# A change to a kernel

A Trainium2 kernel in raw Bass. Each change is traced through the code before it is run; then its result is given, and at the end why.

## The inputs

From the reference program:

~~~python
D_MODEL = 1024
BATCH = 1
SEQ = 256
DEPTH = 2
CTX_LEN = 256
GRID_W = 64
GLA_HEADS = 4
GLA_KEY = D_MODEL // 2
GLA_VAL = D_MODEL
GLA_DK = GLA_KEY // GLA_HEADS
GLA_DV = GLA_VAL // GLA_HEADS
GLA_GATE_RANK = 16
GLA_TAU = 16.0
GLA_CHUNK = 64
MLA_HEADS = D_MODEL // 128
MLA_Q_RANK = 3 * D_MODEL // 8
MLA_KV_RANK = D_MODEL // 4
MLA_NOPE = 128
MLA_ROPE = 64
MLA_V = 128
MLA_SCALE = (MLA_NOPE + MLA_ROPE) ** -0.5
ROPE_F = MLA_ROPE // 4
ROPE_BASE = 10000.0
Q_BLOCK = 128
CONV_CH = D_MODEL
CONV_WIDTH = 31
D_FF = 128 * ((8 * D_MODEL // 3 + 127) // 128)
FFN_CONV_WIDTH = 3
DN_ALPHA = (2.0 * DEPTH) ** 0.25
DN_BETA = (8.0 * DEPTH) ** -0.25
NORM_EPS = 1e-6
IN_SPLITS = (GLA_KEY, GLA_KEY, GLA_VAL, GLA_VAL, GLA_GATE_RANK, GLA_GATE_RANK,
             MLA_Q_RANK, MLA_KV_RANK, MLA_ROPE, 2 * CONV_CH, 3 * D_MODEL)
N_IN = sum(IN_SPLITS)
N_MIXERS = 4
HEAD_DIM = 64
N_HEADS = D_MODEL // HEAD_DIM
ROT_DIM = HEAD_DIM // 4
ROPE_THETA = 500000.0
N_HEADS_DIL = 8
def setup_inputs(seed=0):
    out = dict(first_inputs(seed))
    for name, value in second_inputs(seed + 1).items():
        if name != "x":
            out[name + "_2"] = value
    return out
def setup_inputs(seed=0):
    import zlib
    import numpy as np
    out = dict(_drawn_inputs(seed))
    spreads = {}
    factors = {'ctx': 7.696,
     'c_ctx': 4.781,
     'b_ada': 5.178,
     'b_in': 8.0,
     'gla_wa_f': 8.0,
     'gla_ba_f': 8.0,
     'gla_wa_b': 8.0,
     'gla_ba_b': 8.0,
     'gla_norm_g': 8.0,
     'mla_q_norm': 8.0,
     'mla_kv_norm': 8.0,
     'mla_wuq': 8.0,
     'mla_wukv': 3.214,
     'mla_wo': 2.933,
     'conv_db': 8.0,
     'conv_ln_g': 8.0,
     'conv_ln_b': 8.0,
     'ffn_db': 8.0,
     'g_ple_2': 7.563}
    for name, (base, spread) in spreads.items():
        noise = np.random.default_rng([zlib.crc32(name.encode()), seed]).standard_normal(out[name].shape)
        drawn = base * np.exp(spread * noise) if base else spread * noise
        out[name] = __import__('jax').numpy.asarray(drawn.astype(out[name].dtype))
    for name, factor in factors.items():
        out[name] = (out[name] * factor).astype(out[name].dtype)
    return out
~~~

## The kernel

This version passes the check below. Parts that the changes do not touch are left out, as marked.

~~~python
import math
from contextlib import ExitStack
import numpy as np
import concourse.bass as bass
from concourse import mybir
F32 = mybir.dt.float32
F32R = mybir.dt.float32r
U8 = mybir.dt.uint8
I32 = mybir.dt.int32
ALU = mybir.AluOpType
ACT = mybir.ActivationFunctionType
AX = mybir.AxisListType.X
P = 128
D = 1024
KD = D // P
SEQ = 256
CTX = 256
BANKS = 8
RING = 3
CHUNK = 2048
HEADS = 4
DK, DV = 128, 256
TAU = 16.0
MH = 8
MLA_SCALE = (128 + 64) ** -0.5
TAPS = 31
HALF = TAPS // 2
FF1 = 2816
FT1 = FF1 // P
FF2 = 4096
# ... lines 31 to 35 left out
C_Q, C_K, C_V, C_R, C_GR, C_CQ, C_CKV, C_KR, C_CA, C_CG, C_BG = (
    0, 512, 1024, 2048, 3072, 3104, 3488, 3744, 3808, 4832, 5856)
def shape_constants():
    i = np.arange(P)
    cols, at = ([], []), {}
    def add(name, m, late=0):
# ... lines 42 to 47 left out
    for r in range(P):
        half = (r // 16) % 2
        rot[r + 16 if half == 0 else r - 16, r] = -1.0 if half == 0 else 1.0
    add("rot_axial", rot)
    part = np.zeros((P, P))
# ... lines 53 to 58 left out
    tok = np.arange(SEQ)
# ... lines 60 to 73 left out
    for qt in range(2):
        parts = []
# ... lines 76 to 84 left out
def vector_rows(a):
    def rows(ap):
# ... lines 87 to 90 left out
        for name, c0, n in (("bq", C_Q, 512), ("bk", C_K, 512), ("br", C_R, 1024), ("bcq", C_CQ, 384),
                            ("bckv", C_CKV, 256), ("bca", C_CA, 1024), ("bcg", C_CG, 1024),
                            ("bbg", C_BG, 3072)):
# ... lines 94 to 106 left out
class Plan:
    def __init__(self):
        self.signals = 0
        self.tile_at, self.chunk_at, self.loads = [], [], []
        self.first, self.count, self.chunk0 = {}, {}, {}
        self.units, self.unit_at, self.split_after = [], {}, {}
    def tiles(self, name, n):
        self.first[name], self.count[name] = len(self.tile_at), n
# ... lines 115 to 127 stand in the diff
                self.signals += 1
                self.tile_at.append(self.signals)
            if not ends:
                self.signals += 1
            self.chunk_at.append(self.signals)
        self.count[name] = len(self.tile_at) - self.first[name]
    def last(self, name):
        return self.first[name] + self.count[name] - 1
def build(nc, a, consts, late_consts, masks, const_at, out):
    W = a
# ... lines 138 to 149 left out
    rows = vector_rows(a)
# ... lines 151 to 158 left out
    NG = (r0 + P - 1) // P
    X, AH, AL, WH, WL, b_at = area(
# ... lines 161 to 164 left out
    RAW, CN, MK, VEC, MOD, CT, SC, GR, ST, TA, td_at = area(
# ... lines 166 to 168 left out
    TD, t_at = area(td_at, ("tmp_dve", [P, 4, 512]))
    TC, _ = area(t_at, ("tmp_conv", [P, 4, 512]))
    UP, s_at = area(t_at, ("ffn_up", [P, 4, 2, SEQ + 2]))
    WA, BV, _ = area(t_at, ("gate_w", [P, 1024]), ("v_bias", [P, D]))
    SS, _ = area(t_at, ("gla_state", [P, 2, 4, DV]))
    PB, PT, _ = area(t_at, ("probs", [P, 2, 512]), ("probs_t", [P, 2, 512]))
    VS, _ = area(b_at, ("vector_rows", [P, NG, P]))
    AR, _ = area(s_at, ("mod_rows", [P, 2, 6 * D]))
    XT, _ = area(g_at, ("token_rows", [P, 4, D]))
    V, _ = area(g_at, ("gla_v", [P, 4, D]))
    Q, K, CF, CB, AT, E, _ = area(
        s_at, ("gla_q", [P, 4, 512]), ("gla_k", [P, 4, 512]), ("gla_cf", [P, 4, 512]), ("gla_cb", [P, 4, 512]),
        ("gla_att", [P, 2, 4, SEQ]), ("gla_e", [P, 2, 4, SEQ]))
    KT, _ = area(s_at + 4 * 8192, ("gla_kt", [P, 2, 2, 512]))
    HP, CV, _ = area(s_at, ("conv_in", [P, KD, 2, SEQ + 2 * HALF]), ("conv_out", [P, KD, 512]))
    QN, KN, KR, VM, _ = area(s_at, ("mla_qn", [P, MH, 512]), ("mla_kn", [P, MH, 512]), ("mla_kr", [P, 512]),
                             ("mla_v", [P, 4, D]))
    QR = [TA[:, 0, :], TA[:, 1, :], TD[:, 2, :], TD[:, 3, :]]
    CQ, _ = area(s_at, ("latents", [P, 5, 512]))
    CQS, _ = area(s_at + KD * 2048, ("latent_squares", [P, 5, 512]))
    SQB, _ = area(b_at, ("squares_b", [P, KD, 512]))
    SQG, _ = area(g_at, ("squares_g", [P, KD, 512]))
    H2, _ = area(s_at, ("ffn_h", [P, FT1, 512]))
    QK, V2, C2, PTK, P2, CS, SN, _ = area(
        s_at, ("b2_qk", [P, 24, SEQ]), ("b2_v", [P, 2, 1536]), ("late_consts", [P, late_consts.shape[1]]),
        ("ple_t", [P, 2, SEQ]), ("ple_rows", [P, 2, SEQ]), ("b2_cos", [P, SEQ]), ("b2_sin", [P, SEQ]))
    HF, _ = area(s_at, ("ff_h", [P, FT2, SEQ]))
    Y, SQ2, _ = area(g_at, ("b2_y", [P, KD, SEQ]), ("b2_sq", [P, KD, SEQ]))
    PW, _ = area(b_at + KD * 1024, ("ple_add", [P, KD, SEQ]))
    B2, _ = area(b_at, ("b2_operand", [P, KD, SEQ]))
    PD, PDT, _ = area(t_at, ("dil_probs", [P, 1, 768]), ("dil_probs_t", [P, 1, 768]))
    PS = nc.alloc_psum_tensor("banks", [P, BANKS, 512], F32)
    def cn(name, n0=0, n=None):
        late, c0, w = const_at[name]
        return (C2 if late else CN)[:, c0 + n0:c0 + (w if n is None else n0 + n)]
    def vec(name, m=0, n=1):
        return VEC[:, where[name] + m:where[name] + m + n]
    pl = Plan()
# ... lines 207 to 220 stand in the diff
        ch = []
        for m in range(KD):
            for k0 in range(0, kt, per):
                ch.append(([((0, per, P), view[:, k0:k0 + per, m * P:(m + 1) * P])], int(k0 + per == kt)))
        pl.gemm(name, ch)
    def branch_phase(name, wo, win, c0):
        ch = []
# ... lines 228 to 231 left out
    def units(tag, n, s_tiles, t_tiles):
# ... lines 233 to 240 left out
    pl.tiles("vec", (NG + 3) // 4)
# ... lines 242 to 244 left out
    for l in range(2):
        win = W["w_in"][l]
        cols_phase(f"gr{l}", win, C_GR, P)
# ... lines 248 to 254 stand in the diff
            pl.tiles(f"ga{l}.{c0}", 4 + 4 * len(LEVELS))
            pl.tiles(f"go{l}.{c0}", 4)
            pl.tiles(f"gs{l}.{c0}", 4)
# ... lines 258 to 264 stand in the diff
        branch_phase(f"co{l}", W["conv_wo"][l], win, C_BG + 2 * D)
        cols_phase(f"cq{l}", win, C_CQ, 384)
        cols_phase(f"ckv{l}", win, C_CKV, 256)
        kr = win.rearrange("(t p) n -> p t n", p=P)[:, :, C_KR:C_KR + 64]
# ... lines 269 to 279 left out
        for c0 in sets[l]:
            units(f"m{l}.{c0}", 2 * MH, lambda u: 1, lambda u: 1)
        branch_phase(f"mo{l}", W["mla_wo"][l], win, C_BG + D)
        cols_phase(f"wout{l}", W["w_out"][l], 0, D, False)
        pl.tiles(f"ln1_{l}", 2)
# ... lines 285 to 298 stand in the diff
                    pl.tiles(f"sz{h + 1}", 1)
                pl.tiles(f"sc{h}", 1)
                if h % 2:
                    pl.tiles(f"so{h // 2}", 1)
            cols_phase("b2out0", W["w_out_sb_2"][0], 0, D, False)
# ... lines 304 to 324 stand in the diff
    ring_in = [nc.alloc_semaphore(f"ring_in{s}") for s in range(RING)]
    events = {}
    def ev(name):
        if name not in events:
            events[name] = nc.alloc_semaphore(name)
        return events[name]
    def done(t):
        return pe_done, pl.tile_at[t]
    def freed(t):
        return bank_free[t % BANKS], t // BANKS + 1
    def free(t):
        return bank_free[t % BANKS], 1
    def bank(t, n0=0, n1=512):
        return PS[:, t % BANKS, n0:n1]
    def slot(n):
        return RAW[:, n % RING, :]
    def part(n, spec):
        w = slot(n)
        if spec[0] == "half":
            return w[:, 0:KD * P].rearrange("p (t n) -> p t n", n=P)[:, :, 64 * spec[1]:64 * spec[1] + 64]
        if spec[0] == "uq":
            return w[:, 0:3 * 384].rearrange("p (t n) -> p t n", n=384)[:, :, P * spec[1]:P * spec[1] + P]
        if spec[0] == "uqr":
            return w[:, 0:3 * 384].rearrange("p (t n) -> p t n", n=384)[:, :, 256 + 64 * spec[1]:320 + 64 * spec[1]]
        if spec[0] == "ukv":
            return w[:, 1024 * spec[1]:1024 * spec[1] + 1024].rearrange("p (h c) -> p h c", c=P)
        _, kt, n = spec
        return w[:, 0:kt * n].rearrange("p (t n) -> p t n", n=n)
    ring_count, per_slot = [], [0] * RING
    for n, loads in enumerate(pl.loads):
# ... lines 355 to 358 left out
    def segs(l):
        return range(2 if l == 0 else 1)
    F, N = pl.first, pl.count
    SRC = dict(rows)
    n_rows = sum(2 if g[0][:3] == "bkr" else 1 for g in groups)
# ... lines 364 to 373 stand in the diff
                sp.dma_start(TD.rearrange("p a n -> p (a n)")[:, 0:masks.shape[1]], masks).then_inc(ev("masks_in"), 16)
                for t in range(2):
                    sp.dma_start(XT[:, t, :], a["x"][0, t * P:(t + 1) * P, :]).then_inc(ev("tokens_in"), 16)
                    sp.dma_start(XT[:, 2 + t, :], a["ctx"][0, t * P:(t + 1) * P, :]).then_inc(ev("tokens_in"), 16)
            for l in range(2):
                if n == pl.chunk0[f"gr{l}"]:
                    if l:
                        sp.wait_ge(*done(pl.last("down0")))
                    sp.wait_ge(ev("zeroed"), l + 1)
                    sp.dma_start(WA[0:16, 0:512], a["gla_wa_f"][l]).then_inc(ev("gate_w_in"), 16)
                    sp.dma_start(WA[16:32, 512:1024], a["gla_wa_b"][l]).then_inc(ev("gate_w_in"), 16)
                    sp.dma_start(BV[:, :], a["b_in"][l, C_V:C_V + D].partition_broadcast(P))\
                        .then_inc(ev("v_bias_in"), 16)
            if n == pl.chunk0["sqk"] + RING:
                sp.wait_ge(*done(pl.last("ln2_1")))
                sp.dma_start(C2[:, :], late_consts).then_inc(ev("late_in"), 16)
                sp.dma_start(CS[:, :].bitcast(I32), a["positions_2"][0].partition_broadcast(P))\
                    .then_inc(ev("late_in"), 16)
            for l in range(2):
                if n == (pl.chunk0["sqk"] + RING if l == 0 else pl.chunk0["ffin1"]):
                    if l:
                        sp.wait_ge(*done(F["pt0"]))
                    for t in range(2):
                        sp.dma_start(P2[:, t, :], a["p_2"][l, 0, t * P:(t + 1) * P, :]).then_inc(ev("ple_in"), 16)
        for n, loads in enumerate(pl.loads):
# ... lines 399 to 405 stand in the diff
                sp.dma_start(part(n, spec), src).then_inc(ring_in[n % RING], 16)
        for t in range(2):
            for h in range(2):
                sp.wait_ge(*freed(F["xout"] + 2 * t + h))
# ... lines 410 to 420 stand in the diff
        pool.memset(WA[0:32, :], 0.0).then_inc(ev("zeroed"), 1)
        pool.wait_ge(ev("rows_zeroed"), 1)
        for name, did, k, r in groups:
            w = SRC[name].shape[1]
            for rep in range(2 if name[:3] == "bkr" else 1):
# ... lines 426 to 438 stand in the diff
            if t >= BANKS:
# ... lines 440 to 461 stand in the diff
                parts(t, n, ready)
                ready = None
        def cols(name, kt, opnd, n, ready=None):
            c, t, seen = pl.chunk0[name], F[name], 0
            while t <= pl.last(name):
# ... lines 467 to 469 left out
                for j in range(tiles):
                    start_tile(t)
                    for k in range(kt):
                        if ready and not seen:
                            ready(k)
                        mm = pe.matmul(bank(t, 0, n), w[:, k, j * P:(j + 1) * P], opnd[:, k, 0:n],
                                       start=k == 0, stop=k == kt - 1)
                    mm.then_inc(pe_done, 1)
                    seen = 1
# ... lines 479 to 486 stand in the diff
                start_tile(t)
                for k in range(kt):
# ... lines 489 to 496 left out
                    if k % per == per - 1:
                        mm.then_inc(pe_done, 1)
# ... lines 499 to 562 left out
        for l in range(2):
# ... lines 564 to 569 left out
            mm.then_inc(pe_done, 1)
        e_step = 0
        for l in range(2):
# ... lines 573 to 576 left out
            for m in range(8):
                start_tile(F[f"z{l}"] + m)
                pe.matmul(bank(F[f"z{l}"] + m), WA[0:32, m * P:(m + 1) * P], GR[0:32, :],
                          start=True, stop=True).then_inc(pe_done, 1)
# ... lines 581 to 583 left out
            pe.wait_ge(ev("state_keys"), 2 * (l + 1))
# ... lines 585 to 592 stand in the diff
                for hp in range(2):
# ... lines 594 to 600 left out
                    mm.then_inc(pe_done, 1)
# ... lines 602 to 741 left out
            last = pl.last(f"m{l}.0.v15")
# ... lines 743 to 750 left out
        for l in range(2):
# ... lines 752 to 791 left out
            else:
# ... lines 793 to 831 left out
                last = F["d.v15"]
# ... lines 833 to 847 left out
            for m in range(KD):
# ... lines 849 to 851 left out
                mm.then_inc(pe_done, 1)
# ... lines 853 to 863 left out
    def e_parts(d, s):
        return E[:, d, :, :].rearrange("p h (n w) -> p h n w", w=2 * s)
    def halves(d, s):
        return (slice(s, 2 * s), slice(0, s)) if d == 0 else (slice(0, s), slice(s, 2 * s))
    a_stages = ["m0", "f0", "m1", "f1", "s0", "t0", "u0", "s1", "t1", "u1"]
    a_before = [None, "mo0", "up0", "mo1", "up1", "sv", "ffin0", "pg0", "dv", "ffin1"]
    @block.scalar
    def _(act):
        def op(dst, src, f, inc, **kw):
            act.activation(dst, src, f, **kw).then_inc(*inc)
        n_own, n_root = [0], [0]
        def own(dst, src, f, **kw):
            n_own[0] += 1
            act.activation(dst, src, f, **kw).then_inc(ev("act_chain"), 1)
            act.wait_ge(ev("act_chain"), n_own[0])
# ... lines 879 to 882 left out
        n_split = [0]
# ... lines 884 to 894 stand in the diff
                split(n_split[0])
            if n_split[0] == u + 1 < len(pl.units) and pl.units[u + 1][1] < pl.units[u][1] + RING:
                split(u + 1)
# ... lines 898 to 907 stand in the diff
                n_opnd[0] += 1
                act.wait_ge(ev("a_full"), n_opnd[0])
                op(AH[:, m, 0:n], TD[:, m % 2, 0:n], ACT.Copy, (ev("a_hi"), 1))
        n_opnd = [0]
# ... lines 912 to 958 left out
        for l in range(2):
# ... lines 960 to 1025 left out
            for i in range(2 * KD):
                t, half, m = F[f"conv{l}"] + i, i // 2 % 2, i // 4 * 2 + i % 2
# ... lines 1028 to 1068 left out
            for i in range(12):
# ... lines 1070 to 1072 left out
                dst = QN[:, 2 * hp + j, 0:n] if j < 2 else QR[hp][:, 0:n]
                op(dst, bank(t, 0, n), ACT.Copy, free(t))
            for i in range(16):
                t = F[f"ukv{l}"] + i
                act.wait_ge(*done(t))
                dst = KN[:, i, :] if i < 8 else VM[:, (i - 8) // 2, i % 2 * 512:i % 2 * 512 + 512]
# ... lines 1079 to 1098 left out
            residual(f"wout{l}", l, 2, n, SQB, pl.last(f"mo{l}"))
            scaled(l, "l1g", "l1b", n)
# ... lines 1101 to 1119 stand in the diff
        def post(name, before):
            for m in range(KD):
# ... lines 1122 to 1129 left out
        for l in range(2):
            for m in range(KD):
                if l == 0:
                    act.wait_ge(ev("x_ready"), 3 * KD + m + 1)
                    if m == 0:
                        act.wait_ge(*done(pl.last("ln2_1")))
                        act.wait_ge(*freed(pl.last("ln2_1")))
# ... lines 1137 to 1142 left out
            if l == 0:
                operand(SEQ)
                for i in range(16):
                    t = F["sqk"] + i
                    product(t)
                    op(QK[:, i, :], bank(t, 0, SEQ), ACT.Copy, free(t))
                    ahead(t)
# ... lines 1150 to 1157 stand in the diff
                        t = F[f"sz{h}"]
                        act.wait_ge(*done(t))
# ... lines 1160 to 1171 left out
            else:
# ... lines 1173 to 1179 left out
                act.activation(SN[:, :], SN[:, :], ACT.Sin).then_inc(ev("tables"), 1)
                act.activation(CS[:, :], CS[:, :], ACT.Sin).then_inc(ev("tables"), 1)
# ... lines 1182 to 1189 stand in the diff
                    act.wait_ge(ev("dil_max"), u + 1)
                    if u:
# ... lines 1192 to 1247 left out
    def _(dve):
        n_own = [0]
        def own(ins):
            n_own[0] += 1
            ins.then_inc(ev("dve_chain"), 1)
            dve.wait_ge(ev("dve_chain"), n_own[0])
        tt, stt, ts = dve.tensor_tensor, dve.scalar_tensor_tensor, dve.tensor_scalar
# ... lines 1255 to 1269 left out
        def low(m, w, k):
            n_low[0] += 1
            dve.wait_ge(ev("a_hi"), n_low[0])
            if m == 0 and a_before[k]:
                dve.wait_ge(*done(pl.last(a_before[k])))
            tt(AL[:, m, 0:w], TD[:, m % 2, 0:w], AH[:, m, 0:w].bitcast(F32), ALU.subtract)\
# ... lines 1276 to 1281 stand in the diff
            dve.wait_ge(ev("deviation"), n_root[0])
            own(dve.reciprocal(x, x))
        def rms(t, n, width, dst):
            dve.wait_ge(*done(t))
            ts(dst, bank(t, 0, n), 1.0 / width, None, ALU.mult).then_inc(*free(t))
            dve.wait_ge(*freed(t))
            root(dst)
        def moments(t, n):
            mean, rs = TD[:, 2, 0:n], TD[:, 3, 0:n]
            dve.wait_ge(*done(t))
            ts(mean, bank(t, 0, n), 1.0 / D, None, ALU.mult).then_inc(*free(t))
# ... lines 1293 to 1295 left out
            stt(rs, bank(t + 1, 0, n), 1.0 / D, TD[:, 1, 0:n], ALU.mult, ALU.subtract).then_inc(*free(t + 1))
            dve.wait_ge(*freed(t + 1))
            root(rs)
        def merge(name, n, first, fill=lambda: None):
            for m in range(KD):
# ... lines 1301 to 1303 left out
                dst = G if first else TD
# ... lines 1305 to 1349 left out
        for l in range(2):
# ... lines 1351 to 1356 left out
            for m in range(8):
# ... lines 1358 to 1372 left out
                else:
# ... lines 1374 to 1377 left out
                    ts(cum[:, SEQ:512], cum[:, SEQ:512], TD[:, 1, 1:2], None, ALU.add).then_inc(*free(t))
                    dve.wait_ge(*freed(t))
            dve.wait_ge(*freed(F[f"z{l}"] + 7))
            for m in range(4):
                t = F[f"k{l}"] + m
                dve.wait_ge(*done(t))
                ts(K[:, m, :], bank(t), vec(f"bk{l}", m), None, ALU.add).then_inc(*free(t))
            for m in range(4):
                t = F[f"q{l}"] + m
# ... lines 1387 to 1398 stand in the diff
            for d in range(2):
                st_n[0] += 1
                dve.wait_ge(ev("state_exp"), st_n[0])
                tt(E[:, d, :, :], E[:, d, :, :], K[:, :, SEQ:512], ALU.mult).then_inc(ev("state_keys"), 1)
            for c0 in sets[l]:
# ... lines 1404 to 1409 left out
                def diff(i):
# ... lines 1411 to 1413 left out
                    elif c0 == sets[l][0]:
                        dve.wait_ge(*done(F[f"kt{l}"] + 3))
                    else:
                        dve.wait_ge(*done(F[f"ga{l}.{sets[l][0]}"] + N[f"ga{l}.{c0}"] - 1))
                    cum = gla_parts(CF if d == 0 else CB, s, c0)
                    mid = cum[:, :, :, s - 1:s] if d == 0 else cum[:, :, :, s:s + 1]
# ... lines 1420 to 1454 left out
                if c0 == 0:
                    for d in range(2):
                        dve.wait_ge(ev("end_exp"), 2 * l + d + 1)
                        tt(E[:, d, :, :], E[:, d, :, :], Q[:, :, 0:SEQ], ALU.mult).then_inc(ev("decayed"), 1)
# ... lines 1459 to 1462 left out
            ns = len(segs(l))
            dve.wait_ge(*done(pl.last(f"go{l}.0")))
            dve.memset(HP[:, :, 0:ns, 0:HALF], 0.0)
# ... lines 1466 to 1472 stand in the diff
                   TC[:, 2 + m % 2, 0:ns * SEQ].rearrange("p (s n) -> p s n", n=SEQ),
                   ALU.mult).then_inc(ev("conv_in"), 1)
            def taps():
                ns = len(segs(l))
                for m in range(KD):
                    dst = CV[:, m, 0:n].rearrange("p (s n) -> p s n", n=SEQ)
                    for k in range(TAPS):
# ... lines 1480 to 1486 left out
                        else:
                            stt(dst, src, w, dst, ALU.mult, ALU.add).then_inc(ev("conv_out"), 1)
# ... lines 1489 to 1530 left out
            for c0 in sets[l]:
                nk, tag = 512 - c0, f"m{l}.{c0}"
                def maxima(u):
# ... lines 1534 to 1536 left out
                    ts(ST[:, u % 2, 1:2], ST[:, u % 2, 0:1], -MLA_SCALE, None, ALU.mult).then_inc(ev("neg_max"), 1)
                def value(u):
# ... lines 1539 to 1553 left out
            residual(f"wout{l}", l, n)
            layer_norm(F[f"ln1_{l}"], n, None)
# ... lines 1556 to 1584 stand in the diff
                        .then_inc(ev("a_full"), 1)
                if m:
                    low(m - 1, SEQ, k)
        def post(t, name, g):
            rms(t, SEQ, D, RS)
            for m in range(KD):
# ... lines 1591 to 1593 left out
                tt(X[:, m, 0:SEQ], X[:, m, 0:SEQ], TD[:, m % 2, 0:SEQ], ALU.add).then_inc(ev("resid2"), 1)
                dve.wait_ge(ev("resid2"), resid2[0])
        for l in range(2):
            if l == 0:
# ... lines 1598 to 1603 stand in the diff
                big = 1.5 * 2.0 ** 23
                k = TD[:, 0, 0:SEQ]
                own(ts(k, SN[:, :], 1.0 / (2 * math.pi), None, ALU.mult))
# ... lines 1607 to 1613 left out
                for c in (c1, c2, c3):
                    own(stt(SN[:, :], k, -c, SN[:, :], ALU.mult, ALU.add))
                own(ts(SN[:, :], SN[:, :], math.pi, -math.pi, ALU.min, ALU.max))
# ... lines 1617 to 1622 stand in the diff
                    z, w, lf = TA[:, h % 2, 0:384], TA[:, 2 + h % 2, 0:384], TD[:, h % 2, 0:384]
# ... lines 1624 to 1626 left out
                    tt(lf, lf, mask, ALU.mult).then_inc(ev("failures"), 1)
                def argument(h):
# ... lines 1629 to 1633 left out
                    tt(x, TA[:, h % 2, 0:384], bank(t, 0, 384), ALU.subtract).then_inc(*free(t))
                    dve.wait_ge(*freed(t))
                    ts(x, x, 0.0, None, ALU.min).then_inc(ev("stick_arg"), 1)
                def stick(h):
                    x = TD[:, 2 + h % 2, 0:384]
                    dve.wait_ge(ev("stick_exp"), h + 1)
                    tt(x, x, mask, ALU.mult).then_inc(ev("sticks"), 1)
                    if h % 2:
                        t = F[f"so{h // 2}"]
                        dve.wait_ge(*done(t))
                        if h == 1:
                            dve.wait_ge(*done(pl.last("wout1")))
                        dve.tensor_copy(B2[:, h // 2, :], bank(t, 0, SEQ)).then_inc(*free(t))
                failures(0)
                for h in range(16):
                    argument(h)
                    if h < 15:
# ... lines 1651 to 1660 stand in the diff
                    if u >= 2:
# ... lines 1662 to 1671 left out
                    ts(ST[:, u % 2, 1:2], ST[:, u % 2, 0:1], -1.0, None, ALU.mult).then_inc(ev("dil_max"), 1)
                def dvalue(u):
# ... lines 1674 to 1677 left out
                    dve.tensor_copy(B2[r, h // 2, qt * P:(qt + 1) * P], PS[r, t % BANKS, 0:P]).then_inc(*free(t))
                dmax(0)
                for u in range(16):
# ... lines 1681 to 1685 left out
                    ts(PD[:, 0, 0:nk], PD[:, 0, 0:nk], ST[:, u % 2, 3:4], None, ALU.mult).then_inc(ev("probs"), 1)
                    if u:
                        dvalue(u - 1)
                dvalue(15)
# ... lines 1690 to 1700 stand in the diff
                resid2[0] += 1
                tt(X[:, m, 0:SEQ], X[:, m, 0:SEQ], TD[:, m % 2, 0:SEQ], ALU.add).then_inc(ev("resid2"), 1)
# ... lines 1703 to 1727 left out
~~~

## The check

Each version is built for the chip and then run in the instruction-level simulator with its race detector on. The run must end, and the outputs must be finite and agree with the reference within bounds. A version can fail by a data race, a semaphore race, a deadlock, NaN or inf, wrong values, a read of memory that it has not written, or a refusal by the build. The simulator fills memory that was never written with NaN and refuses most reads of bytes that still belong to an earlier tile. The race detector takes semaphore waits and drains, with what follows from them, as order. Queue order serves between TensorE's matmuls and transposes, except in the row-tile case below; on another engine it does not order a compute instruction's write after an earlier compute instruction's read, whatever the distance. It also counts as data races, when nothing orders them, two engines on one PSUM bank and 32-partition quadrant, reads included; two matmuls from different row tiles of one tiling mode into one bank and quadrant; and two Pool instructions in which different Q7 cores both read or both write the same 16 partitions, the cores being counted from each operand's start partition. A wait on an engine's compute instruction covers its earlier compute instructions. Most reads of SBUF or PSUM bytes last written under another tensor's name are refused, padding included.

## Change 1, to the kernel above

~~~diff
--- before.py
+++ after.py
@@ -115,13 +115,27 @@
         for _ in range(n):
             self.signals += 1
             self.tile_at.append(self.signals)
-    def gemm(self, name, chunks, split=lambda i: False):
+    def values(self, name, chunks, tokens, shared):
+        self.first[name], self.chunk0[name] = len(self.tile_at), len(self.chunk_at)
+        for loads in chunks:
+            self.units.append((self.signals + 1, len(self.loads), "rows", 0, shared))
+            self.units.append((self.signals + 1 + tokens, len(self.loads), "rows", 1, shared))
+            self.split_after[len(self.loads)] = len(self.units)
+            self.loads.append(loads)
+            self.signals += 1
+            for _ in range(tokens):
+                self.unit_at[len(self.tile_at)] = len(self.units) - 1
+                self.signals += 1
+                self.tile_at.append(self.signals)
+            self.chunk_at.append(self.signals)
+        self.count[name] = len(self.tile_at) - self.first[name]
+    def gemm(self, name, chunks, split=lambda i: False, shared=False):
         self.first[name], self.chunk0[name] = len(self.tile_at), len(self.chunk_at)
         for i, (loads, ends) in enumerate(chunks):
             if split(i):
                 for j in range(ends):
                     self.unit_at[len(self.tile_at) + j] = len(self.units)
-                    self.units.append((len(self.tile_at) + j, len(self.loads), j))
+                    self.units.append((self.signals + j + 1, len(self.loads), "cols", j, shared))
                 self.split_after[len(self.loads)] = len(self.units)
             self.loads.append(loads)
             for _ in range(ends):
@@ -207,14 +221,14 @@
     def cols_chunk(w, c0, n=256):
         kt = w.shape[0] // P
         return [((0, kt, n), w.rearrange("(t p) n -> p t n", p=P)[:, :, c0:c0 + n])]
-    def cols_phase(name, w, c0, n, split=True):
+    def cols_phase(name, w, c0, n, split=True, shared=False):
         ch = []
         for c in range(0, n, 256):
             k = min(256, n - c)
             ch.append((cols_chunk(w, c0 + c, k), k // P))
-        pl.gemm(name, ch, lambda i: split)
-    def value_phase(name, w, c0s):
-        pl.gemm(name, [(cols_chunk(w, c0), 2) for c0 in c0s], lambda i: True)
+        pl.gemm(name, ch, lambda i: split, shared)
+    def value_phase(name, w, c0s, tokens, shared=False):
+        pl.values(name, [cols_chunk(w, c0) for c0 in c0s], tokens, shared)
     def deep_phase(name, w, per):
         kt = w.shape[0] // P
         view = w.rearrange("(t p) n -> p t n", p=P)
@@ -248,7 +262,7 @@
         pl.tiles(f"z{l}", 8)
         cols_phase(f"k{l}", win, C_K, 512)
         cols_phase(f"q{l}", win, C_Q, 512)
-        value_phase(f"v{l}", win, range(C_V, C_V + D, 256))
+        value_phase(f"v{l}", win, range(C_V, C_V + D, 256), 4)
         pl.tiles(f"kt{l}", 4)
         pl.tiles(f"st{l}", 4)
         for c0 in sets[l]:
@@ -258,7 +272,7 @@
         ch = []
         for c in range(0, D, 256):
             ch += [(cols_chunk(win, C_CA + c), 2), (cols_chunk(win, C_CG + c), 2)]
-        pl.gemm(f"conv{l}", ch, lambda i: True)
+        pl.gemm(f"conv{l}", ch, lambda i: True, l == 1)
         cols_phase(f"r{l}", win, C_R, D)
         branch_phase(f"wo{l}", W["gla_wo"][l], win, C_BG)
         pl.tiles(f"cln{l}", 2)
@@ -285,14 +299,14 @@
         ch = []
         for c in range(0, FF1, 256):
             ch += [(cols_chunk(W["ffn_wup"][l], c), 2), (cols_chunk(W["ffn_wup"][l], FF1 + c), 2)]
-        pl.gemm(f"up{l}", ch, lambda i: True)
+        pl.gemm(f"up{l}", ch, lambda i: True, l == 1)
         deep_phase(f"down{l}", W["ffn_wdown"][l], 11)
         pl.tiles(f"ln2_{l}", 2)
     for l in range(2):
         pl.tiles(f"mpre{l}", 1)
         if l == 0:
-            cols_phase("sqk", W["w_in_sb_2"][0], 0, 2 * D)
-            value_phase("sv", W["w_in_sb_2"][0], range(2 * D, 3 * D, 256))
+            cols_phase("sqk", W["w_in_sb_2"][0], 0, 2 * D, shared=True)
+            value_phase("sv", W["w_in_sb_2"][0], range(2 * D, 3 * D, 256), 2, True)
             pl.tiles("sz0", 1)
             for h in range(16):
                 if h < 15:
@@ -304,21 +318,21 @@
         else:
             wd = W["w_in_dil_2"][0]
             pl.gemm("dqk", [(cols_chunk(wd, g * 1536 + c), 2) for g in range(3) for c in range(0, 1024, 256)],
-                    lambda i: True)
+                    lambda i: True, True)
             pl.tiles("drot", 24)
-            value_phase("dv", wd, [g * 1536 + 1024 + c for g in range(3) for c in (0, 256)])
+            value_phase("dv", wd, [g * 1536 + 1024 + c for g in range(3) for c in (0, 256)], 2, True)
             units("d", 16, lambda u: u % 2 + 1, lambda u: u % 2 + 1)
             cols_phase("b2out1", W["w_out_dil_2"][0], 0, D, False)
         pl.tiles(f"mpost{l}", 1)
         pl.tiles(f"fpre{l}", 1)
-        cols_phase(f"ffin{l}", W["w_ff_in_2"][l], 0, FF2)
+        cols_phase(f"ffin{l}", W["w_ff_in_2"][l], 0, FF2, shared=True)
         deep_phase(f"ffout{l}", W["w_ff_out_2"][l], 16)
         pl.tiles(f"fpost{l}", 1)
         pl.tiles(f"ple{l}", 1)
         pl.tiles(f"pt{l}", 1)
         wp = W["w_ple_2"][l].rearrange("(t p) n -> p t n", p=P)
         pl.gemm(f"pw{l}", [([((0, 2, D), wp)], 8)])
-        cols_phase(f"pg{l}", W["w_ple_gate_2"][l], 0, D)
+        cols_phase(f"pg{l}", W["w_ple_gate_2"][l], 0, D, shared=True)
     pl.tiles("xout", 4)
     pe_done = nc.alloc_semaphore("pe_done")
     bank_free = [nc.alloc_semaphore(f"bank_free{b}") for b in range(BANKS)]
@@ -364,10 +378,19 @@
     STEPS = [(s, d) for s in [P] + LEVELS for d in range(2)]
     core = ExitStack()
     block = core.enter_context(nc.Block())
+    by_dve, helped = [], 0
+    for spec in pl.units:
+        helped += spec[4]
+        by_dve.append(helped)
+    def wait_low(engine, u):
+        engine.wait_ge(ev("w_lo_pool"), u + 1)
+        if by_dve[u]:
+            engine.wait_ge(ev("w_lo_dve"), by_dve[u])
     @block.sync
     def _(sp):
         for i, c in enumerate((a["c"][0], a["c_ctx"])):
-            sp.dma_start(CT[:, i, :], c.rearrange("(t p) -> p t", p=P), allow_slow_non_contiguous=True).then_inc(ev("c_in"), 16)
+            sp.dma_start(CT[:, i, :], c.rearrange("(t p) -> p t", p=P), allow_slow_non_contiguous=True)\
+                .then_inc(ev("c_in"), 16)
         def small_loads(n):
             if n == RING:
                 sp.dma_start(CN[:, :], consts).then_inc(ev("consts_in"), 16)
@@ -399,7 +422,7 @@
             small_loads(n)
             if n >= RING:
                 if n - RING in pl.split_after:
-                    sp.wait_ge(ev("w_lo"), pl.split_after[n - RING])
+                    wait_low(sp, pl.split_after[n - RING] - 1)
                 else:
                     sp.wait_ge(pe_done, pl.chunk_at[n - RING])
             for spec, src in loads:
@@ -410,11 +433,21 @@
             sp.dma_start(out[0, t * P:(t + 1) * P, :], XT[:, t, :]).then_inc(ev("stored"), 16)
         sp.wait_ge(ev("stored"), 32)
     def unit(u):
-        _, c, j = pl.units[u]
+        _, c, kind, j, _ = pl.units[u]
         spec = pl.loads[c][0][0]
+        if kind == "rows":
+            hi, lo = (w[:, u % 2, :, :].rearrange("p t n -> p (t n)").rearrange("p (t n) -> p t n", n=256)
+                      for w in (WH, WL))
+            return c, part(c, spec)[:, 4 * j:4 * j + 4, :], hi, lo
         if spec[0] == "half":
-            return c, slot(c)[:, 0:KD * P].rearrange("p (t n) -> p t n", n=P)
-        return c, part(c, spec)[:, :, j * P:(j + 1) * P]
+            w = slot(c)[:, 0:KD * P].rearrange("p (t n) -> p t n", n=P)
+        else:
+            w = part(c, spec)[:, :, j * P:(j + 1) * P]
+        return c, w, WH[:, u % 2, :, :], WL[:, u % 2, :, :]
+    def share(u):
+        kt = 4 if pl.units[u][2] == "rows" else KD
+        mid = kt if not pl.units[u][4] else 1 if kt == 4 else 3
+        return slice(0, mid), slice(mid, kt)
     @block.gpsimd
     def _(pool):
         pool.memset(VS[:, :, :], 0.0).then_inc(ev("rows_zeroed"), 1)
@@ -426,13 +459,14 @@
                 pool.dma_start(VS[r % P:r % P + k, r // P, rep * w:rep * w + w],
                                SRC[name][did:did + k, :]).then_inc(ev("rows_in"), 16)
         for u in range(len(pl.units)):
-            if pl.units[u][0] == F["gr1"]:
+            if u == pl.unit_at[F["gr1"]]:
                 pool.wait_ge(*done(pl.last("down0")))
                 pool.memset(WA[0:32, :], 0.0).then_inc(ev("zeroed"), 1)
-            c, w = unit(u)
+            c, w, hi, lo = unit(u)
+            k = share(u)[0]
             pool.wait_ge(ev("w_hi"), u + 1)
-            pool.tensor_tensor(WL[:, u % 2, :, :], w, WH[:, u % 2, :, :].bitcast(F32),
-                               ALU.subtract).then_inc(ev("w_lo"), 1)
+            pool.tensor_tensor(lo[:, k, :], w[:, k, :], hi[:, k, :].bitcast(F32),
+                               ALU.subtract).then_inc(ev("w_lo_pool"), 1)
     @block.tensor
     def _(pe):
         def start_tile(t):
@@ -440,22 +474,17 @@
                 pe.wait_ge(*freed(t - BANKS))
         def arrived(n):
             pe.wait_ge(ring_in[n % RING], ring_count[n])
-        def parts(t, n, ready, tokens=None):
+        def parts(t, n, ready):
             u = pl.unit_at[t]
-            pe.wait_ge(ev("w_lo"), u + 1)
+            wait_low(pe, u)
             start_tile(t)
-            wh, wl = WH[:, u % 2, :, :], WL[:, u % 2, :, :]
-            for tok in range(tokens or 1):
-                for k in range(KD):
-                    if ready:
-                        ready(k)
-                    for w, x in ((wh, AH), (wh, AL), (wl, AH)):
-                        first, last = k == 0 and w is wh and x is AH, k == KD - 1 and w is wl
-                        if tokens:
-                            mm = pe.matmul(bank(t, tok * P, tok * P + P), x[:, k, tok * P:(tok + 1) * P], w[:, k, :],
-                                           start=first, stop=last)
-                        else:
-                            mm = pe.matmul(bank(t, 0, n), w[:, k, :], x[:, k, 0:n], start=first, stop=last)
+            _, _, wh, wl = unit(u)
+            for k in range(KD):
+                if ready:
+                    ready(k)
+                for w, x in ((wh, AH), (wh, AL), (wl, AH)):
+                    mm = pe.matmul(bank(t, 0, n), w[:, k, :], x[:, k, 0:n], start=k == 0 and w is wh and x is AH,
+                                   stop=k == KD - 1 and w is wl)
             mm.then_inc(pe_done, 1)
         def cols_a(name, n, ready=None):
             for t in range(F[name], F[name] + N[name]):
@@ -479,8 +508,22 @@
                     t += 1
                 c += 1
         def rows_of(name, tokens):
-            for t in range(F[name], F[name] + N[name]):
-                parts(t, 0, None, tokens)
+            for t0 in range(F[name], F[name] + N[name], tokens):
+                for half in range(2):
+                    u = pl.unit_at[t0] - 1 + half
+                    wait_low(pe, u)
+                    _, _, wh, wl = unit(u)
+                    for tok in range(tokens):
+                        t = t0 + tok
+                        if not half:
+                            start_tile(t)
+                        for k in range(4):
+                            for w, x in ((wh, AH), (wh, AL), (wl, AH)):
+                                mm = pe.matmul(bank(t, 0, 256), x[:, 4 * half + k, tok * P:(tok + 1) * P], w[:, k, :],
+                                               start=not half and k == 0 and w is wh and x is AH,
+                                               stop=half == 1 and k == 3 and w is wl)
+                        if half or tok == tokens - 1:
+                            mm.then_inc(pe_done, 1)
         def deep(name, kt, per, opnd, n, ready):
             c, t = pl.chunk0[name], F[name]
             for m in range(KD):
@@ -585,8 +628,8 @@
             for d in range(2):
                 for tok in range(2):
                     turn(F[f"kt{l}"] + 2 * d + tok, [E[:, d, h, tok * P:(tok + 1) * P] for h in range(4)])
-            for i in range(8):
-                pe.wait_ge(*freed(F[f"v{l}"] + i))
+            for i in range(BANKS):
+                pe.wait_ge(*freed(pl.last(f"v{l}") - i))
             for i in range(4):
                 pe.wait_ge(*freed(F[f"kt{l}"] + i))
             for d in range(2):
@@ -884,11 +927,11 @@
         def split(u):
             assert n_split[0] == u
             n_split[0] += 1
-            c, w = unit(u)
+            c, w, hi, _ = unit(u)
             act.wait_ge(ring_in[c % RING], ring_count[c])
             if u >= 2:
-                act.wait_ge(*done(pl.units[u - 2][0]))
-            op(WH[:, u % 2, :, :], w, ACT.Copy, (ev("w_hi"), 1))
+                act.wait_ge(pe_done, pl.units[u - 2][0])
+            op(hi, w, ACT.Copy, (ev("w_hi"), 1))
         def product(t):
             u = pl.unit_at[t]
             while n_split[0] <= u:
@@ -898,10 +941,12 @@
             act.wait_ge(*done(t))
         def ahead(t):
             u = pl.unit_at[t] + 2
-            if n_split[0] == u < len(pl.units) and pl.units[u][1] < pl.units[u - 2][1] + RING:
+            if pl.units[u - 2][0] == pl.tile_at[t] and n_split[0] == u < len(pl.units) and pl.units[u][1] < pl.units[u - 2][1] + RING:
                 split(u)
         def operand(n):
             before = a_before[n_opnd[0] // KD]
+            for _ in range(2):
+                split(n_split[0])
             if before:
                 act.wait_ge(*done(pl.last(before)))
             for m in range(KD):
@@ -1101,19 +1146,18 @@
             operand(n)
             act.wait_ge(ev("up_zeroed"), l + 1)
             def ffn_sigmoid(m):
-                act.wait_ge(ev("ffn_conv"), 2 * (FT1 * l + m) + 1)
-                op(TA[:, m % 2, 0:n], TD[:, 0, 0:n], ACT.Sigmoid, (ev("ffn_sig"), 1))
+                act.wait_ge(ev("ffn_conv"), 2 * FT1 * l + m // 2 * 4 + m % 2 + 1)
+                op(TA[:, m % 2, 0:n], TD[:, m % 2, 0:n], ACT.Sigmoid, (ev("ffn_sig"), 1))
             for i in range(2 * FT1):
                 t, half, m = F[f"up{l}"] + i, i // 2 % 2, i // 4 * 2 + i % 2
                 product(t)
                 if m >= 2:
-                    act.wait_ge(ev("ffn_conv"), 2 * (FT1 * l + m - 2) + half + 1)
+                    act.wait_ge(ev("ffn_conv"), 2 * FT1 * l + i - 3)
                 op(UP[:, 2 * half + m % 2, 0:len(segs(l)), 1:1 + SEQ],
                    bank(t, 0, n).rearrange("p (s n) -> p s n", n=SEQ), ACT.Copy, free(t))
                 ahead(t)
-                if half and m:
-                    ffn_sigmoid(m - 1)
-            ffn_sigmoid(FT1 - 1)
+                if half:
+                    ffn_sigmoid(m)
             residual(f"down{l}", l, 5, n, SQG, pl.last(f"wout{l}"))
             scaled(l, "l2g", "l2b", n)
         resid2 = [0]
@@ -1150,8 +1194,7 @@
                 for i in range(N["sv"]):
                     t = F["sv"] + i
                     product(t)
-                    op(V2[:, :, i * P:(i + 1) * P], bank(t, 0, 256).rearrange("p (k n) -> p k n", k=2), ACT.Copy,
-                       free(t))
+                    op(V2[:, i % 2, i // 2 * 256:i // 2 * 256 + 256], bank(t, 0, 256), ACT.Copy, free(t))
                     ahead(t)
                 for h in range(17):
                     if h < 16:
@@ -1182,8 +1225,7 @@
                 for i in range(N["dv"]):
                     t = F["dv"] + i
                     product(t)
-                    op(V2[:, :, i * P:(i + 1) * P], bank(t, 0, 256).rearrange("p (k n) -> p k n", k=2), ACT.Copy,
-                       free(t))
+                    op(V2[:, i % 2, i // 2 * 256:i // 2 * 256 + 256], bank(t, 0, 256), ACT.Copy, free(t))
                     ahead(t)
                 def dexp(u):
                     nk = 384 * (u % 2 + 1)
@@ -1276,6 +1318,17 @@
                 .then_inc(ev("operand_a"), 1)
             dve.wait_ge(ev("operand_a"), n_low[0])
         n_low = [0]
+        def lows(u):
+            for v in range(n_unit[0], min(u + 1, len(pl.units))):
+                if pl.units[v][4]:
+                    _, w, hi, lo = unit(v)
+                    k = share(v)[1]
+                    dve.wait_ge(ev("w_hi"), v + 1)
+                    tt(lo[:, k, :], w[:, k, :], hi[:, k, :].bitcast(F32), ALU.subtract).then_inc(ev("w_lo_dve"), 1)
+            n_unit[0] = max(n_unit[0], u + 1)
+        def lows_for(name, t):
+            lows(pl.unit_at[min(t + 1, pl.last(name))])
+        n_unit = [0]
         def root(x):
             n_root[0] += 1
             ts(x, x, 0.0, EPS, ALU.max, ALU.add).then_inc(ev("variance"), 1)
@@ -1387,12 +1440,11 @@
                 dve.wait_ge(*done(t))
                 ts(Q[:, m, 0:n], bank(t, 0, n), vec(f"bq{l}", m), DK ** -0.5, ALU.add, ALU.mult).then_inc(*free(t))
             dve.wait_ge(ev("v_bias_in"), 16 * (l + 1))
-            for i in range(8):
+            for i in range(16):
                 t = F[f"v{l}"] + i
-                c = slice(i * P, (i + 1) * P)
+                c = slice(i // 4 * 256, i // 4 * 256 + 256)
                 dve.wait_ge(*done(t))
-                tt(V[:, :, c], bank(t).rearrange("p (k n) -> p k n", k=4),
-                   BV[:, c].unsqueeze(1).broadcast_to([P, 4, P]), ALU.add).then_inc(*free(t))
+                tt(V[:, i % 4, c], bank(t, 0, 256), BV[:, c], ALU.add).then_inc(*free(t))
             for d, (cum, at_) in enumerate(((CF, 511), (CB, SEQ))):
                 tt(E[:, d, :, :], cum[:, :, at_:at_ + 1].broadcast_to([P, 4, SEQ]), cum[:, :, SEQ:512],
                    ALU.subtract).then_inc(ev("state_diff"), 1)
@@ -1466,7 +1518,9 @@
             own(dve.memset(HP[:, :, 0:ns, HALF + SEQ:], 0.0))
             for m in range(KD):
                 t = F[f"conv{l}"] + m // 2 * 4 + m % 2
+                lows_for(f"conv{l}", t)
                 dve.wait_ge(*freed(t))
+                lows_for(f"conv{l}", t + 2)
                 dve.wait_ge(*freed(t + 2))
                 tt(HP[:, m, 0:ns, HALF:HALF + SEQ],
                    TC[:, m % 2, 0:ns * SEQ].rearrange("p (s n) -> p s n", n=SEQ),
@@ -1556,29 +1610,32 @@
             dve.memset(UP[:, :, :, 0:1], 0.0)
             dve.memset(UP[:, :, :, 1 + SEQ:], 0.0).then_inc(ev("up_zeroed"), 1)
             operand_a(2 * l + 1, l, 3, len(segs(l)))
-            for m in range(FT1):
-                ns = len(segs(l))
-                for half in range(2):
-                    t = F[f"up{l}"] + m // 2 * 4 + 2 * half + m % 2
-                    u = UP[:, 2 * half + m % 2, 0:ns, :]
-                    dst = TD[:, half, 0:n].rearrange("p (s n) -> p s n", n=SEQ)
-                    i = half * FT1 + m
-                    dve.wait_ge(*freed(t))
-                    own(ts(dst, u[:, :, 0:SEQ], vec(f"fdw{l}", i), vec(f"fdb{l}", i), ALU.mult, ALU.add))
-                    own(stt(dst, u[:, :, 1:1 + SEQ], vec(f"fdw{l}", 2 * FT1 + i), dst, ALU.mult, ALU.add))
-                    stt(dst, u[:, :, 2:2 + SEQ], vec(f"fdw{l}", 4 * FT1 + i), dst, ALU.mult,
-                        ALU.add).then_inc(ev("ffn_conv"), 1)
-                dve.wait_ge(ev("ffn_conv"), 2 * (FT1 * l + m + 1))
-                own(tt(TD[:, 1, 0:n], TD[:, 0, 0:n], TD[:, 1, 0:n], ALU.mult))
-                dve.wait_ge(ev("ffn_sig"), FT1 * l + m + 1)
-                tt(H2[:, m, 0:n], TD[:, 1, 0:n], TA[:, m % 2, 0:n], ALU.mult).then_inc(ev("ffn_h"), 1)
-                dve.wait_ge(ev("ffn_h"), FT1 * l + m + 1)
+            for i in range(2 * FT1):
+                t, half, m = F[f"up{l}"] + i, i // 2 % 2, i // 4 * 2 + i % 2
+                lows_for(f"up{l}", t)
+                u = UP[:, 2 * half + m % 2, 0:len(segs(l)), :]
+                dst = TD[:, 2 * half + m % 2, 0:n].rearrange("p (s n) -> p s n", n=SEQ)
+                j = half * FT1 + m
+                dve.wait_ge(*freed(t))
+                own(ts(dst, u[:, :, 0:SEQ], vec(f"fdw{l}", j), vec(f"fdb{l}", j), ALU.mult, ALU.add))
+                own(stt(dst, u[:, :, 1:1 + SEQ], vec(f"fdw{l}", 2 * FT1 + j), dst, ALU.mult, ALU.add))
+                stt(dst, u[:, :, 2:2 + SEQ], vec(f"fdw{l}", 4 * FT1 + j), dst, ALU.mult,
+                    ALU.add).then_inc(ev("ffn_conv"), 1)
+                if half:
+                    dve.wait_ge(ev("ffn_conv"), 2 * FT1 * l + i + 1)
+                    gate, value = TD[:, m % 2, 0:n], TD[:, 2 + m % 2, 0:n]
+                    own(tt(value, gate, value, ALU.mult))
+                    dve.wait_ge(ev("ffn_sig"), FT1 * l + m + 1)
+                    tt(H2[:, m, 0:n], value, TA[:, m % 2, 0:n], ALU.mult).then_inc(ev("ffn_h"), 1)
+                    dve.wait_ge(ev("ffn_h"), FT1 * l + m + 1)
             residual(f"down{l}", l, n)
             layer_norm(F[f"ln2_{l}"], n, None)
         resid2 = [0]
         RS = GR[:, 0:SEQ]
+        a_phase = dict(zip(range(4, 10), ("sqk", "ffin0", "pg0", "dqk", "ffin1", "pg1")))
         def pre(t, k, g):
             rms(t, SEQ, D, RS)
+            lows_for(a_phase[k], F[a_phase[k]])
             for m in range(KD + 1):
                 if m < KD:
                     stt(TD[:, m % 2, 0:SEQ], X[:, m, 0:SEQ], vec(g, m), RS, ALU.mult, ALU.mult)\
@@ -1598,6 +1655,7 @@
                 dve.wait_ge(ev("x_ready"), 4 * KD)
             pre(F[f"mpre{l}"], 4 + 3 * l, f"mpre{l}")
             if l == 0:
+                lows(pl.unit_at[F["sqk"] + 7])
                 dve.wait_ge(ev("late_in"), 32)
                 own(dve.tensor_copy(SN[:, :], CS[:, :].bitcast(I32)))
                 own(ts(SN[:, :], SN[:, :], cn("invf"), None, ALU.mult))
@@ -1617,6 +1675,7 @@
                 own(stt(CS[:, :], SN[:, :], -1.0, SN[:, :], ALU.mult, ALU.min))
                 ts(CS[:, :], CS[:, :], math.pi / 2, None, ALU.add).then_inc(ev("angles"), 1)
                 dve.wait_ge(ev("angles"), 1)
+                lows(pl.unit_at[pl.last("sv")])
                 mask = cn("stick")
                 def failures(h):
                     dve.wait_ge(ev("stick_softplus"), h + 1)
@@ -1651,10 +1710,12 @@
                         failures(h + 1)
                     stick(h)
             else:
+                lows(pl.unit_at[pl.last("dqk")])
                 dve.wait_ge(ev("tables"), 2)
                 for i in range(24):
                     dve.wait_ge(*freed(F["dqk"] + i))
                     rotate(F["drot"] + i, QK[:, i, :], CS[:, :], SN[:, :], "rope_d", i % 2)
+                lows(pl.unit_at[pl.last("dv")])
                 def dmax(u):
                     qt = u % 2
                     sm = TD[:, 2 * qt:2 * qt + 2, :].rearrange("p a n -> p (a n)")
@@ -1690,11 +1751,13 @@
             post(F[f"mpost{l}"], f"b2out{l}", f"mpost{l}")
             pre(F[f"fpre{l}"], 5 + 3 * l, f"fpre{l}")
             for m in range(FT2):
+                lows_for(f"ffin{l}", F[f"ffin{l}"] + m)
                 dve.wait_ge(*freed(F[f"ffin{l}"] + m))
                 tt(HF[:, m, :], HF[:, m, :], HF[:, m, :], ALU.mult).then_inc(ev("ff_h"), 1)
             post(F[f"fpost{l}"], f"ffout{l}", f"fpost{l}")
             pre(F[f"ple{l}"], 6 + 3 * l, f"ple{l}")
             for m in range(KD):
+                lows_for(f"pg{l}", F[f"pg{l}"] + m)
                 dve.wait_ge(*freed(F[f"pw{l}"] + m))
                 dve.wait_ge(*freed(F[f"pg{l}"] + m))
                 own(tt(TD[:, m % 2, 0:SEQ], PW[:, m, :], TA[:, m % 2, 0:SEQ], ALU.mult))
~~~

### Trace

1. Hunks in order.
- `values` is new: two "rows" units per chunk, `1 + tokens` signals. `gemm` stores a signal number, kind and `shared` in each unit.
- The phase helpers pass `tokens` and `shared`. conv1, up1 and every later split phase are shared.
- `w_lo` becomes `w_lo_pool` plus `w_lo_dve`. `wait_low` is used by SP and PE, and `unit` returns hi and lo views.
- `share` divides the k tiles between Pool and VectorE, both writing WL.
- `rows_of` uses one bank per token. The wait before the state tiles covers the last eight v tiles.
- ACT: `split` waits on a signal, `ahead` is gated, `operand` gains two splits, and FFN and V2 indexing change.
- DVE: `lows` and `lows_for` are placed, V has 16 tiles, and the FFN loop is reordered over TD[0..3].

2. Signals of a value phase. With tokens=4 and signals=S, the units are (S+1) and (S+5). `self.signals += 1` followed by four increments makes the tiles S+2..S+5. PE increments in half 0 only at `tok == tokens - 1` (S+1), then once per token in half 1 (S+2..S+5). With tokens=2: S+1, then S+2 and S+3. `unit_at` names the second unit and `rows_of` takes `unit_at[t0] - 1 + half`. The counts agree.

3. Banks. v has 4 chunks × 4 = 16 tiles, each 256 fp32 columns in its own bank. Half 0 opens banks t0..t0+3 with `start` once each and half 1 adds to them. No second group opens in those banks, so no has_written bits are lost. `start_tile(t)` waits for t-8, which the consumer has already passed. DVE writes `V[:, i % 4, c]` with c = i//4*256: i=0 gives 0:256, i=15 gives token 3, 768:1024. V2 covers 8 tiles to 1024 (sv) and 12 tiles to 1536 (dv). All are covered.

4. Views and shares. A WH half is 8×128 = 1024 words and views as 4×256; `part(...)[:, 4*j:4*j+4, :]` matches. Pool takes k 0:3 and DVE 3:8, or 0:1 and 1:4 for rows, so the two are disjoint. Both are SBUF elementwise subtractions, legal on either engine.

5. Can DVE overwrite WL still read by PE? `dve.wait_ge(ev("w_hi"), v + 1)` follows ACT's `act.wait_ge(pe_done, pl.units[u - 2][0])`, so unit v-2 is finished. The slot reload waits for both counters through `split_after - 1`, including the second unit of a chunk. That closes it.

6. FFN loop. i=0,1 are gates 0,1 in TD[0],TD[1]; i=2,3 are values in TD[2],TD[3]. ACT reuses a UP row at i=4 and waits for conv count 1, which is i-3. At i=43 it waits for 40, the count after i=39. Sigmoid 0 waits for count 1, sigmoid 1 for 2, sigmoid 2 for 5. Gate 2 overwrites TD[0] at i=4, after DVE waited for `ffn_sig` of m=0 at i=2. TA row reuse at m=2 follows DVE's count 5, which covers `ffn_h` of m=0. No race appears.

7. Does DVE's lookahead deadlock up1? At i, `lows_for` needs w_hi of unit i+1. ACT splits that in `ahead(i-1)` or `product(i)`, after only tile i-1 is done. DVE issues it before `freed(i)`. At i=0, `operand` has split both. In conv1, m=1 asks through `lows_for(t+2)` for unit 4, split at `ahead` of tile 2 or at `product(3)`; the `conv_in` of m=0 came earlier. The `min(t + 1, last)` clamp handles the end. These phases advance.

8. The two splits in `operand`: does `n_split` always sit at the new phase's first unit? Each `split(u)` waits for unit u-2, so only two units may be split before the new operand exists. For m0, units 0 and 1 have no PE wait. For up, the preceding mo unit is followed by four wout chunks, so `pl.units[u + 1][1] < pl.units[u][1] + RING` is false and nothing is split early. sqk follows the down chunks, ffin0 follows four b2out0 chunks, and pg0 follows ffout0 and pw0. All of those start level.

9. The s1 operand differs. The plan appends `pg0` (four chunks, eight units) as the last phase of l=0, then `mpre1` (one tile, no chunk), then `dqk`. With c the last pg0 chunk, the first dqk chunk is c+1, and c+1 < c+3. `product` on the last pg0 tile therefore runs `split(u + 1)`, which is dqk unit 0, unless `ahead` of the tile before did so already. If pg0 also uses `ahead`, its last call splits dqk unit 1. ACT's pg0 loop is left out, but the units need `split`, and the printed callers are `product`, `ahead` and `operand`.

10. Entering the operand of s1, n_split is at least dqk 1. With only unit 0 split, the new loop runs split(dqk 1), which waits for the last pg0 unit and passes. Next, split(dqk 2) runs `act.wait_ge(pe_done, pl.units[u - 2][0])`, the signal of dqk tile 0. If unit 1 was already split, split(dqk 2) is the first call and waits for the same signal.

11. Can PE finish dqk tile 0? It multiplies by AH and AL of the new operand. AH is written by `op(AH[:, m, 0:n], ...)` only below the two splits in the same ACT stream. AL comes from DVE `low`, which waits for `a_hi` from those writes. PE thus lacks its operand, ACT is parked on PE, and DVE is parked on `a_hi`. How PE's `ready` waits is partly left out, but it must wait for `operand_a` or equivalent; otherwise it would read pg0's operand. Pool and SP issue none of the missing signals. The old `operand` issued no split there, so its early dqk splits were harmless.

12. Forecast. Steps 2 to 7 found no earlier race or wrong value. The cycle of ACT, PE and DVE at the dqk operand lies on every schedule, because split order and unit indices are fixed at build time. The remaining doubt is the unprinted ACT loop for pg0. The expected failure is a deadlock on entry to the dilated block, after layer 0 of the second part.

Verdict before the run: it deadlocks (chance of passing: 8 in 100).

### Result

The version deadlocked.

~~~text
DeadlockException: Deadlock detected!
simulate(): machine quiescent with 53 timeline(s) still parked — deadlock:
  core 0 I-14759: parked on SemWait { wait: SyncWait { sync_type: semaphore, id: 128, ant_name: Some("operand_a"), wait_mode: sem_ge_imm, wait_value: Some(57), wait_reg: None }, receive_overhead_ns: 29 }
  core 0 I-147
~~~

## Trying a fix

Steps 9 to 11 found it. `operand_a` 57 is 7 * 8 + 1, the first slice of operand 7, `s1`. The waiter is likely PE; the second line is cut. `operand` needs an absolute bound, the new phase's second unit; only `pg0` meets the next split phase directly.

~~~diff
--- before.py
+++ after.py
@@ -911,4 +911,5 @@
     a_stages = ["m0", "f0", "m1", "f1", "s0", "t0", "u0", "s1", "t1", "u1"]
     a_before = [None, "mo0", "up0", "mo1", "up1", "sv", "ffin0", "pg0", "dv", "ffin1"]
+    a_opens = ["gr0", "up0", "gr1", "up1", "sqk", "ffin0", "pg0", "dqk", "ffin1", "pg1"]
     @block.scalar
     def _(act):
@@ -946,5 +947,6 @@
         def operand(n):
             before = a_before[n_opnd[0] // KD]
-            for _ in range(2):
+            opens = pl.unit_at[F[a_opens[n_opnd[0] // KD]]]
+            while n_split[0] < opens + 2:
                 split(n_split[0])
             if before:
~~~

At `s1` the loop now stops after `dqk` units 0 and 1, whose waits name `pg0` signals, so ACT reaches the `AH` writes. VectorE's `lows_for` in `pre` still finds both units split. The other nine operands should split the same two units as before. The main risk is a fault behind this one: the dilated phases, `ffin1` and `pg1` have not yet run to the end, and their ACT loops are partly left out. Chance of passing: 85 in 100.

The patched version passed the check.

The run confirms that the eighth operand and every phase behind it now complete in the simulator; the patched version was not run on a chip. The patch cures the fault: the two early splits stay and no wait is loosened. "only `pg0` meets the next split phase directly" is too wide: `sqk` runs straight into `sv`, and `dqk` into `dv`, on the same operand. Only `pg0` does so before a new operand. The "new phase's second unit" does not fit `gr0` and `gr1`, which have one unit each: there the bound takes in the first unit of `k0` or `k1`, which uses the same operand. The last six names in `a_opens` repeat the phases of VectorE's `a_phase`.

## Why change 1 failed

The rule comes from the code's own waits: `split(u)` waits for the last product of unit u - 2, so before a new operand is written only the first two units that use it may be split, counting those already split. Earlier, `operand` split nothing, and `product` took up the rest after the `AH` writes. A chip would hang too: the Trainium skill's page "Debugging Trainium Hangs" names unsatisfiable semaphore waits as a cause. No chip run is shown.

The trace in hindsight. Steps 9 to 11 decided it, and they hold. Step 9 rested on the left-out `pg0` loop but covered both starting counts, one unit or two, and both reach unit 2. Step 11 inferred the unprinted `ready` wait; the message supports it. Step 8's claim that the other phases start level agrees with the seven operands completed before the stop. The pass of the patched version also supports steps 2 to 7, whose lines it keeps, in the simulator only.

To carry over. When a fixed number of prefetch steps is put ahead of an operand's production, compute the prefetch counter on entry for every phase, above all where two split phases have adjacent chunks, and check that no prefetch waits for a tile that needs this operand.
